# A change to a kernel

A Trainium2 kernel in raw Bass. Each change is traced through the code before it is run; then its result is given, and at the end why.

## The inputs

From the reference program:

~~~python
D_MODEL = 1024
BATCH = 1
SEQ = 512
DEPTH = 2
N_MIXERS = 2
CHUNK = 128
GMLP_WIDTH = D_MODEL
GMLP_GROUPS = 8
GMLP_GROUP_DIM = GMLP_WIDTH // GMLP_GROUPS
RWKV_HEAD = 64
RWKV_HEADS = D_MODEL // RWKV_HEAD
DECAY_LORA = 64
AAA_LORA = 64
MV_LORA = 32
GATE_LORA = 160
D_FF = 4 * D_MODEL
N_A = (DEPTH + 1) // 2
N_B = DEPTH // 2
N_VRES = max(N_B - 1, 0)
ALPHA = (2.0 * DEPTH) ** 0.25
BETA = (8.0 * DEPTH) ** -0.25
LN_EPS = 1e-5
GN_EPS = 64e-5
kernel_name = 'hybrid_gmlp_rwkv7_deepnorm_trunk'
~~~

The reference program's inputs, by name, type and shape:

~~~text
x: float32 [1, 512, 1024]
ln1_g: float32 [2, 1024]
ln1_b: float32 [2, 1024]
ln2_g: float32 [2, 1024]
ln2_b: float32 [2, 1024]
ffn_w1: float32 [2, 1024, 4096]
ffn_w2: float32 [2, 4096, 1024]
gm_w_in: float32 [1, 1024, 2048]
gm_vn_g: float32 [1, 1024]
gm_vn_b: float32 [1, 1024]
gm_ws: float32 [1, 8, 128, 128]
gm_bs: float32 [1, 8, 128]
gm_w_out: float32 [1, 1024, 1024]
rw_mu: float32 [1, 6, 1024]
rw_w_rkv: float32 [1, 3, 1024, 1024]
rw_w0: float32 [1, 1024]
rw_w1: float32 [1, 1024, 64]
rw_w2: float32 [1, 64, 1024]
rw_a0: float32 [1, 1024]
rw_a1: float32 [1, 1024, 64]
rw_a2: float32 [1, 64, 1024]
rw_g1: float32 [1, 1024, 160]
rw_g2: float32 [1, 160, 1024]
rw_k_k: float32 [1, 1024]
rw_k_a: float32 [1, 1024]
rw_r_k: float32 [1, 16, 64]
rw_gn_g: float32 [1, 1024]
rw_gn_b: float32 [1, 1024]
rw_w_o: float32 [1, 1024, 1024]
rw_v0: float32 [0, 1024]
rw_v1: float32 [0, 1024, 32]
rw_v2: float32 [0, 32, 1024]
~~~

## The kernel

This version passes the check below. Parts that the changes do not touch are left out, as marked.

~~~python
import math
from contextlib import ExitStack
import concourse.bass as bass
from concourse import mybir
P = 128
SLOTS = 4
LN_EPS = 1e-5
GN_EPS = 64e-5
BASE = 8
LEVELS = (8, 16)
Q = 32
ALU = mybir.AluOpType
# ... lines 13 to 18 left out
        self.sem, self.n = sem, 0
# ... lines 20 to 32 left out
def trunk(nc, x, ln1_g, ln1_b, ln2_g, ln2_b, ffn_w1, ffn_w2, gm_w_in, gm_vn_g, gm_vn_b, gm_ws, gm_bs,
          gm_w_out, rw_mu, rw_w_rkv, rw_w0, rw_w1, rw_w2, rw_a0, rw_a1, rw_a2, rw_g1, rw_g2, rw_k_k,
          rw_k_a, rw_r_k, rw_gn_g, rw_gn_b, rw_w_o, out):
    _, S, D = x.shape
    depth, _, FF = ffn_w1.shape
    GROUPS = gm_ws.shape[1]
    TT, KT, FT = S // P, D // P, FF // P
    ALPHA = (2.0 * depth) ** 0.25
    HALF = D // 2
# ... lines 42 to 65 left out
    SLABS = sum(s[2] for s in stream)
    first_slab, first_act, at, act_at = {}, {}, 0, 0
    for name, kind, count, _ in stream:
        first_slab[name] = at
# ... lines 70 to 73 left out
    with ExitStack() as ctx:
        here = [(nc.sbuf_base + 31) // 32 * 32]
        def sb(name, shape, dtype=F32, at=None):
            size = 4
            for s in shape[1:]:
                size *= s
            where = here[0] if at is None else at
            if at is None:
                here[0] += (size + 31) // 32 * 32
            place[name] = where
            return nc.alloc_sbuf_tensor_at(name, shape, dtype, offset=where)
        place = {}
        def sem(name):
            return ctx.enter_context(nc.semaphore(name))
        raw = sb("raw", [P, SLOTS, D])
        w_hi = sb("w_hi", [P, SLOTS, D], F32R)
        w_lo = sb("w_lo", [P, SLOTS, D], F32R)
        a_hi = sb("a_hi", [P, SLOTS, S], F32R)
        a_lo = sb("a_lo", [P, SLOTS, S], F32R)
# ... lines 93 to 99 left out
        ident = sb("ident", [P, P])
# ... lines 101 to 112 left out
        def over(name, shape):
            size = 4
            for n in shape[1:]:
                size *= n
            where, cursor[0] = cursor[0], cursor[0] + (size + 31) // 32 * 32
            assert cursor[0] <= cursor[1], name
            return sb(name, shape, at=where)
# ... lines 120 to 144 left out
        xxT = over("xxT", [P, KT, S])
        lora_mix = over("lora_mix", [P, 2, 3, S])
        mix = over("mix", [P, SLOTS, S])
        stage = over("stage", [P, 2, D])
        cursor[:] = place["xT_hi"], place["k_k"]
        early = over("early", [P, 2, 4, HALF])
        late = over("late", [P, 3, 2, HALF])
        SIG, AA, KK, RR = range(4)
        GG, VV = range(2)
        tok_ar = over("tok_ar", [P, 2, HALF])
        tok_bk = over("tok_bk", [P, 3, 2, HALF])
        A_, R_, B_, K_ = range(4)
        turned4 = over("turned4", [P, 2, PAIRS, 4, P])
        p_prev0, p_inv0, p_mid0 = (sb(name, [P, HALF], at=place["turned4"] + (PAIRS * 4 * P + m * HALF) * 4)
                                   for m, name in enumerate(("p_prev0", "p_inv0", "p_mid0")))
        kkn, scratch, k_gain = (over(name, [P, HALF]) for name in ("kkn", "scratch", "k_gain"))
# ... lines 161 to 167 stand in the diff
        B_A, B_R, K_A, K_R = range(4)
        inverse = over("inverse", [P, 2, HH, 2 * Q])
        diag, in_block, grown, grown_t, left = (over(name, [P, HH, Q]) for name in
                                                ("diag", "in_block", "grown", "grown_t", "left"))
# ... lines 172 to 183 stand in the diff
        halves = sb("halves", [P, 2])
        select = sb("select", [P, BASE])
        decays = sb("decays", [P, 3, PAIRS, 2])
        passing = sb("passing", [P, PAIRS])
        small = sb("small", [P, 11, HH])
        SQ, NORM, RNORM, YSUM, YVAR, YSTD, YR, BONUS = range(8)
        proj = nc.dram_tensor("proj", (6, TT, P, D), F32, kind="Internal").ap()
        bank = [ctx.enter_context(nc.psum_tensor(f"bank{b}", [P, S], F32)) for b in range(8)]
# ... lines 192 to 197 stand in the diff
        v_read = sem("v_read")
        x_in = [sem(f"x_in{t}") for t in range(TT)]
        gains_in, ws_arrived, bs_arrived = sem("gains_in"), sem("ws_arrived"), sem("bs_arrived")
        ident_ready, ws_masked, wsT_summed, wsT_ready = sem("ident_ready"), sem("ws_masked"), sem("wsT_summed"), sem("wsT_ready")
# ... lines 202 to 212 left out
        late_used = sem("late_used")
        y_scaled, bonus_scaled = sem("y_scaled"), sem("bonus_scaled")
        cum_summed, lx_ready, exp_ready = sem("cum_summed"), sem("lx_ready"), sem("exp_ready")
        kk_scaled, kk_squared, ss_ready, norm_ready, k_ready = (
            sem("kk_scaled"), sem("kk_squared"), sem("ss_ready"), sem("norm_ready"), sem("k_ready"))
        tok_ready, rk_ready, turned_summed, turned_ready = sem("tok_ready"), sem("rk_ready"), sem("turned_summed"), sem("turned_ready")
        gram_summed, gram_ready, base_ready = sem("gram_summed"), sem("gram_ready"), sem("base_ready")
        spread_ready, replicated, base_linked = sem("spread_ready"), sem("replicated"), sem("base_linked")
        diag_ready, level_ready, level_summed, left_ready, level_grown, corner_ready, placed = (
            sem("diag_ready"), sem("level_ready"), sem("level_summed"), sem("left_ready"), sem("level_grown"),
            sem("corner_ready"), sem("placed"))
# ... lines 224 to 228 left out
        y_summed, s_summed = sem("y_summed"), sem("s_summed")
        yc_ready, yq_ready, yvar_ready, ystd_ready, yr_ready, bonus_ready = (
            sem("yc_ready"), sem("yq_ready"), sem("yvar_ready"), sem("ystd_ready"), sem("yr_ready"),
            sem("bonus_ready"))
        prep_linked, end_linked, pool_linked, rk_scaled = (
            sem("prep_linked"), sem("end_linked"), sem("pool_linked"), sem("rk_scaled"))
        y_turned, yT_ready = [sem("y_turned0"), sem("y_turned1")], [sem("yT_ready0"), sem("yT_ready1")]
        STEPS = 2 * TT
# ... lines 237 to 239 left out
        def gram_banks(n, g=0):
            return (K_GRAM if g else GRAM) if n.i else (0, 1, 2, 3)
        def decay_banks(n):
# ... lines 243 to 249 stand in the diff
            for i in range(STEPS):
                iteration(Step(i), Step(i - 1) if i else None, Step(i + 1) if i + 1 < STEPS else None,
                          Step(i - 2) if i > 1 else None)
        block = ctx.enter_context(nc.Block())
        @block.sync
        def _(sp):
            def load(name, source, i, j):
                n0 = first_slab[name]
                if n0 + j >= SLOTS or not isinstance(i, int) or i > 0:
                    sp.wait_ge(w_lo_ready, i * SLOTS + (n0 + j - SLOTS + 1))
                dst = raw[:, j, :]
                if KIND[name] == "columns":
                    dst = dst.rearrange("p (k c) -> p k c", c=P)
                sp.dma_start(dst, source(i * SLOTS + j)).then_inc(raw_in[j], 16)
            def load_early(t, half):
                sp.dma_start(early[:, half, :, :],
# ... lines 266 to 272 left out
            for name, _, count, source in stream:
                if count == KT:
                    for i in range(count // SLOTS):
                        for j in range(SLOTS):
# ... lines 277 to 279 left out
                            if (name, i, j) == ("rw_out", 0, 1):
# ... lines 281 to 288 left out
                                for step in range(2, STEPS + 2):
                                    if step < STEPS:
                                        sp.wait_ge(tok_ready, 4 * (step - 1))
                                        sp.wait_ge(rk_ready, step - 1)
                                        load_early(step // 2, step % 2)
                                    if step > 4:
                                        sp.wait_ge(late_used, step - 4)
                                        load_late(step - 2)
                                sp.wait_ge(y_summed, STEPS - 1)
# ... lines 298 to 306 left out
                        if (name, i) == ("key", 0):
                            sp.wait_ge(slab_used, first_slab["key"])
# ... lines 309 to 316 left out
                else:
                    for j in range(SLOTS):
                        load(name, source, 0, j)
                    if name == "down0":
                        sp.wait_ge(slab_used, first_slab["down0"])
# ... lines 322 to 351 left out
        def _(pool):
            nc.gpsimd.memset(ident[:], 0.0).then_inc(pool_done, 1)
# ... lines 354 to 356 left out
            def low_weights(i, j):
                pool.wait_ge(w_hi_ready, i * SLOTS + (j + 1))
                nc.gpsimd.tensor_tensor(w_lo[:, j, :], raw[:, j, :], w_hi[:, j, :].bitcast(F32),
                                        ALU.subtract).then_inc(w_lo_ready, 1)
            def low_groups(first, end):
                with pool.Fori(first, end) as i:
                    for j in range(SLOTS):
                        low_weights(i, j)
# ... lines 365 to 371 left out
            done = Tally(pool_done)
            done.n = 1
            def then(instruction):
                pool.wait_ge(pool_done, done.inc(instruction))
# ... lines 376 to 405 left out
            pool.wait_ge(a_lo_ready, first_act["key"] + 2)
# ... lines 407 to 424 left out
            def scale_k(n):
                now, gain = early[:, n.half], k_a[:, n.half * HALF:(n.half + 1) * HALF]
# ... lines 427 to 431 left out
                if n.i == 0:
# ... lines 433 to 435 left out
                    nc.gpsimd.tensor_tensor(now[:, KK, :], now[:, KK, :], k_gain[:], ALU.add).then_inc(k_ready, 1)
# ... lines 437 to 441 left out
                nc.gpsimd.tensor_tensor(now[:, KK, :], now[:, KK, :], k_gain[:], ALU.mult).then_inc(k_ready, 1)
            def bonus_terms(n):
                half, col = n.half, slice(n.half * HALF, (n.half + 1) * HALF)
                pool.wait_ge(early_in[half], n.loaded())
                pool.wait_ge(k_ready, n.nth(1, 1))
                if n.i:
                    pool.wait_ge(bonus_ready, n.i)
# ... lines 449 to 451 left out
                nc.gpsimd.tensor_tensor(rk[:], rk[:], r_k[:, col], ALU.mult).then_inc(rk_ready, 1)
                pool.wait_ge(rk_ready, n.nth(1, 1))
            def finish(s):
                half, col, now = s.half, slice(s.half * HALF, (s.half + 1) * HALF), yc[:, s.i % 2, :]
# ... lines 456 to 464 left out
                nc.gpsimd.tensor_tensor(y_tok[:, s.t, col], now, late[:, s.i % 3, GG, :], ALU.mult
                                        ).then_inc(late_used, 1)
                pool.wait_ge(late_used, s.nth(1, 1))
# ... lines 468 to 478 left out
            pool.wait_ge(a_lo_ready, first_act["value"] + KT)
            scale_k(Step(0))
            then(nc.gpsimd.memset(start[:], 0.0))
            pool.wait_ge(slab_used, first_slab["rw_out"])
            then(nc.gpsimd.memset(inverse[:], 0.0))
            nc.gpsimd.tensor_scalar(k_rest[:], k_a[:], -1.0, 1.0, ALU.mult, ALU.add).then_inc(zeroed, 1)
            pool.wait_ge(zeroed, 1)
            for z in range(2):
# ... lines 487 to 495 stand in the diff
                act.wait_ge(x_ready if q > 1 else v_ready, max(q - 1, 1) * TT)
                nc.scalar.dma_start(gains[:, 0, :], g.partition_broadcast(P).rearrange("p a n -> p (a n)")
                                    ).then_inc(gains_in, 16)
                nc.scalar.dma_start(gains[:, 1, :], b.partition_broadcast(P).rearrange("p a n -> p (a n)")
                                    ).then_inc(gains_in, 16)
            def round_weights(i, j, n0):
                n0, j = n0 + j // SLOTS * SLOTS, j % SLOTS
                act.wait_ge(raw_in[j], i * 16 + 16 * (n0 // SLOTS + 1))
                if not isinstance(i, int) or n0 + i * SLOTS >= SLOTS:
                    act.wait_ge(slab_used, i * SLOTS + (n0 + j - SLOTS + 1))
                nc.scalar.activation(w_hi[:, j, :], raw[:, j, :], ACT.Copy).then_inc(w_hi_ready, 1)
            AHEAD = 2
            def ahead(i, j, n0):
                if isinstance(i, int) and n0 + i * SLOTS + j + AHEAD >= SLABS:
                    return
                round_weights(i, j + AHEAD, n0)
            def row_product(name, count, source, wait_source=None, begun=0):
                n0 = first_slab[name]
                def left(i, j):
                    if isinstance(i, int) and i * SLOTS + j < begun:
                        return
                    if wait_source is not None:
                        wait_source(i * SLOTS + j)
                    nc.scalar.activation(a_hi[:, j, :], source(i * SLOTS + j), ACT.Copy).then_inc(a_hi_ready, 1)
# ... lines 520 to 567 left out
            nc.scalar.activation(a_hi[:, 0, :], xT[:, 0, PAD:], ACT.Copy).then_inc(a_hi_ready, 1)
            round_weights(0, 1, 0)
            row_product("v", KT, lambda k: xT[:, k, PAD:], begun=1)
            for t in range(TT):
                if t < TT - 1:
                    act.wait_ge(tile_summed, t + 1)
                else:
                    next_weights("v", KT)
                    act.wait_ge(slab_used, first_slab["u"])
# ... lines 577 to 579 left out
            for f in range(KT):
# ... lines 581 to 584 left out
                if f == KT - 1:
                    for k in range(2):
                        act.wait_ge(gated, 2 * k + 2)
                        nc.scalar.activation(a_hi[:, k, :], gatedT[:, k, :], ACT.Copy).then_inc(a_hi_ready, 1)
                act.wait_ge(slab_used, n0 + f + 1)
                nc.scalar.activation(uT[:, f, :], bank[f % SLOTS][:], ACT.Gelu).then_inc(bank_read, 1)
                if f == 3:
                    for h in range(2):
                        act.wait_ge(wsT_summed, h + 1)
                        nc.scalar.activation(wsT[:, 4 * h:4 * h + 4, :], bank[6 + h][:].rearrange("p (g t) -> p g t", t=P),
                                             ACT.Copy).then_inc(wsT_ready, 1)
# ... lines 596 to 601 left out
            def mlp(layer):
                n0 = first_slab[f"up{layer}"]
                def up_body(i, j, further=True):
                    act.wait_ge(slab_used, i * SLOTS + (n0 + j + 1))
# ... lines 606 to 629 left out
            def projected(u, t, function, weights=None):
# ... lines 631 to 637 left out
                nc.scalar.dma_start(proj[(SIG, AA, 4 + GG, KK, RR, 4 + VV)[u], t], stage[:, z % 2, :]).then_inc(stage_out[z % 2], 16)
            def square_kk(n):
                act.wait_ge(kk_scaled, n.nth(1, 1))
                nc.scalar.activation(scratch[:], kkn[:], ACT.Square).then_inc(kk_squared, 1)
# ... lines 642 to 653 left out
            def turned_pairs(n):
                for p in range(PAIRS):
                    act.wait_ge(turned_summed, n.nth(PAIRS, p + 1))
                    nc.scalar.activation(turned4[:, n.half, p].rearrange("p a t -> p (a t)"), bank[gram_banks(n)[p]][:],
                                         ACT.Copy).then_inc(turned_ready, 1)
            products = ("key", "receptance", "value")
            def left_operand(u, k):
                act.wait_ge(x_mixed, u * KT + k + 1)
                act.wait_ge(a_hi_ready, first_act["key"] + 2)
                nc.scalar.activation(a_hi[:, k % SLOTS, :], mix[:, k % SLOTS, :], ACT.Copy).then_inc(a_hi_ready, 1)
# ... lines 664 to 667 left out
            for u, name in enumerate(products):
# ... lines 669 to 679 left out
                for t in range(TT):
                    if t < TT - 1:
                        act.wait_ge(tile_summed, row_products.index(name) * (TT - 1) + t + 1)
                    else:
# ... lines 684 to 686 left out
                        act.wait_ge(slab_used, n0 + KT)
# ... lines 688 to 701 left out
            def copy_xa(s):
                if s.i == 0:
                    for z in range(2):
                        act.wait_ge(stage_out[z], 16 * 6 * TT // 2)
                act.wait_ge(x_summed, s.nth(1, 1))
                nc.scalar.activation(xs[TOP, :], bank[X_BANK][TOP, :], ACT.Copy).then_inc(chain_copied, 1)
            def copy_ua(s):
                act.wait_ge(ua_summed, s.nth(1, 1))
                nc.scalar.activation(us[TOP, :], bank[U_BANK][TOP, :], ACT.Copy).then_inc(chain_copied, 1)
            def copy_xb(s):
                act.wait_ge(x_carried, s.nth(1, 1))
                nc.scalar.activation(xs[BOTTOM, :], bank[X_BANK][BOTTOM, :], ACT.Copy).then_inc(chain_copied, 1)
            def copy_ub(s):
                act.wait_ge(ub_summed, s.nth(1, 1))
                nc.scalar.activation(us[BOTTOM, :], bank[U_BANK][BOTTOM, :], ACT.Copy).then_inc(chain_copied, 1)
# ... lines 717 to 720 left out
            def copy_corner(q):
# ... lines 722 to 725 left out
                for m in (0, 2):
                    nc.scalar.activation(inverse[quadrant(m), q.half, :, Q:2 * Q],
                                         bank[LEVEL][quadrant(m), HH * Q:].rearrange("p (h c) -> p h c", c=Q), ACT.Copy
                                         ).then_inc(corner_ready, 1)
            def square_y(s):
                act.wait_ge(yc_ready, s.nth(1, 1))
                nc.scalar.activation(y_square[:], yc[:, s.i % 2, :], ACT.Square).then_inc(yq_ready, 1)
            def of_head(ap, h):
                return ap[:, h * N:(h + 1) * N]
            def scale_y(s):
                act.wait_ge(yr_ready, s.nth(1, 1))
                for h in range(HH):
                    now = of_head(yc[:, s.i % 2, :], h)
                    last = nc.scalar.activation(now, now, ACT.Copy, scale=small[:, YR, h:h + 1])
                last.then_inc(y_scaled, 1)
            def scale_bonus(s):
                act.wait_ge(late_in[s.i % 3], s.loaded_late())
                act.wait_ge(bonus_ready, s.nth(1, 1))
                if s.i:
                    act.wait_ge(late_used, s.i)
                for h in range(HH):
                    last = nc.scalar.activation(of_head(bonus_v, h), of_head(late[:, s.i % 3, VV, :], h), ACT.Copy,
                                                scale=small[:, BONUS + s.i % 4, h:h + 1])
                last.then_inc(bonus_scaled, 1)
            def pass_state(s, pairs):
                if s.i + 2 >= STEPS:
# ... lines 752 to 754 left out
                for p in pairs:
                    for e in range(2):
                        own = slice(e * N, (e + 1) * N)
                        last = nc.scalar.activation(start[own, s.half, p, own], bank[ROWS][own, p * N:(p + 1) * N],
# ... lines 759 to 764 stand in the diff
            def iteration(q, s, n, before):
                copy_diagonal(q)
                if s:
                    copy_xa(s)
                if n:
                    square_kk(n)
                if before:
                    scale_bonus(before)
                if s:
# ... lines 774 to 779 stand in the diff
                if s:
                    copy_ub(s)
                if before:
                    std_y(before)
# ... lines 784 to 789 left out
                    pass_state(s, range(0, PAIRS - 1))
                copy_left(q, 2)
                if s:
# ... lines 793 to 839 stand in the diff
            ahead(1, 0, first_slab["rw_out"])
            left_y(4)
            left_y(5)
            left_y(6)
            ahead(1, 1, first_slab["rw_out"])
            left_y(7)
            finish_norm("rw_out", KT, 3, 3, True)
# ... lines 847 to 850 left out
        def _(dve):
            done = Tally(dve_done)
            def then(instruction):
                dve.wait_ge(dve_done, done.inc(instruction))
            then(nc.vector.memset(xT[:, :, 0:PAD], 0.0))
# ... lines 856 to 858 left out
            def low_of(i, j, m0, source):
                dve.wait_ge(a_hi_ready, i * SLOTS + (m0 + j + 1))
                nc.vector.tensor_tensor(a_lo[:, j, :], source(i * SLOTS + j), a_hi[:, j, :].bitcast(F32),
                                        ALU.subtract).then_inc(a_lo_ready, 1)
# ... lines 863 to 871 left out
            def normalise(y, var_before, result, between=None, add=None, by_half=False):
# ... lines 873 to 885 left out
                for n, part in enumerate(parts):
                    then(nc.vector.scalar_tensor_tensor(y[:, part], y[:, part], mean_var[:, 0:1], gains[:, 0, part],
                                                        ALU.subtract, ALU.mult))
                    nc.vector.scalar_tensor_tensor(y[:, part], y[:, part], rstd[:, 0:1], gains[:, 1, part],
                                                   ALU.mult, ALU.add).then_inc(x_half if n + 1 < len(parts) else result, 1)
            def residual_norm(name, which, times, split=True):
                dve.wait_ge(gains_in, 32 * (which + 2))
                product = row_products.index(name)
                for t in range(TT):
                    def add(h):
# ... lines 896 to 902 left out
                        else:
                            dve.wait_ge(slab_used, first_slab[name] + COUNT[name])
# ... lines 905 to 923 left out
            def split_x(t, times):
# ... lines 925 to 928 left out
                for h in range(2):
                    k = slice(4 * h, 4 * h + 4)
                    nc.vector.tensor_tensor(xT_lo[:, k, here], src[:, k, :], xT_hi[:, k, here].bitcast(F32),
                                            ALU.subtract).then_inc(xT_split, 1)
# ... lines 933 to 1011 left out
            def by_head(ap):
                return ap.rearrange("p (h n) -> p h n", n=N)
            def per_head(k):
                return small[:, k, :].unsqueeze(2).broadcast_to([P, HH, N])
# ... lines 1016 to 1049 left out
            def decay_k(n):
                now = early[:, n.half]
# ... lines 1052 to 1054 left out
            def decay_r(n):
                now = early[:, n.half]
# ... lines 1057 to 1072 left out
            def centre_y(s):
# ... lines 1074 to 1076 left out
                dve.wait_ge(y_summed, s.nth(1, 1))
                end_link(s, 1, nc.vector.tensor_reduce(small[:, YSUM, :], by_head(bank[Y_BANK][:]), AX.X, ALU.add))
                end_link(s, 2, nc.vector.tensor_scalar(small[:, YSUM, :], small[:, YSUM, :], 1.0 / N, None, ALU.mult))
                if s.i >= 2:
                    dve.wait_ge(late_used, s.i - 1)
# ... lines 1082 to 1088 left out
            def rstd_y(s):
# ... lines 1090 to 1092 left out
                nc.vector.reciprocal(small[:, YR, :], small[:, YSTD, :]).then_inc(yr_ready, 1)
# ... lines 1094 to 1099 left out
            def mask_grams(n, g):
                for b in range(PAIRS):
# ... lines 1102 to 1104 left out
                    nc.vector.tensor_tensor(gram[:, n.half, h:h + 3:2, 2 * g:2 * g + 2, :],
                                            bank[gram_banks(n, g)[b]][:].rearrange("p (e a t) -> p e a t", e=2, a=2),
                                            keep_before[:].unsqueeze(1).broadcast_to([P, 2, 2, P]),
                                            ALU.mult).then_inc(gram_ready, 1)
            def spread_rows(q):
# ... lines 1110 to 1113 left out
                nc.vector.tensor_tensor(spread[:].rearrange("p (j h c) -> p j h c", j=FAR, h=HH),
                                        block_n[:, :, 1:].unsqueeze(1).broadcast_to([P, FAR, HH, FAR]),
                                        select[:, 0:FAR].unsqueeze(2).unsqueeze(3).broadcast_to([P, FAR, HH, FAR]),
                                        ALU.mult).then_inc(spread_ready, 1)
            def invert_blocks(q):
                dve.wait_ge(replicated, q.nth(1, 1))
# ... lines 1120 to 1174 left out
            first_step, last_step = Step(0), Step(STEPS - 1)
# ... lines 1176 to 1183 left out
            then(nc.vector.tensor_reduce(select[:], ident[:].rearrange("p (m j) -> p j m", j=BASE), AX.X, ALU.add))
            for c in range(BASE):
                here = select[:, c:c + 1].broadcast_to([P, HH])
                then(nc.vector.tensor_copy(terms[:, :, c, c], here))
                if c == 0:
                    then(nc.vector.tensor_copy(block_inv[:, :, 0], here))
            mask_grams(first_step, 0)
            dve.wait_ge(slab_used, first_slab["rw_out"])
            mask_grams(first_step, 1)
# ... lines 1193 to 1217 stand in the diff
            residual_norm("down1", 3, None)
        @block.tensor
        def _(pe):
# ... lines 1221 to 1234 stand in the diff
                nc.tensor.matmul(bank[2 * t + h][:], a_hi[:, j, tok], w_hi[:, j, col], start=False, stop=False)
                nc.tensor.matmul(bank[2 * t + h][:], a_hi[:, j, tok], w_lo[:, j, col], start=False, stop=False)
                return nc.tensor.matmul(bank[2 * t + h][:], a_lo[:, j, tok], w_hi[:, j, col], start=False, stop=stop)
            def row_product(name, count, turning=None, bank_free=None, split_turns=False,
                            first_tiles=range(TT), begun=False, between=None):
                n0, m0 = first_slab[name], first_act[name]
                def arrived(i, j):
                    pe.wait_ge(w_hi_ready, i * SLOTS + (n0 + j + 1))
                    pe.wait_ge(w_lo_ready, i * SLOTS + (n0 + j + 1))
                    pe.wait_ge(a_hi_ready, i * SLOTS + (m0 + j + 1))
                    pe.wait_ge(a_lo_ready, i * SLOTS + (m0 + j + 1))
                def group(i, start):
                    for j in range(SLOTS):
                        arrived(i, j)
                        for t in first_tiles if start and j == 0 else range(TT):
                            if start and j == 0 and bank_free is not None:
                                bank_free(t)
                            last = row_tile(j, t, start and j == 0, False)
                        last.then_inc(slab_used, 1)
# ... lines 1254 to 1258 left out
                for t in range(TT):
                    if name in normed and t > 0:
                        for h in range(2):
                            for j in range(SLOTS):
                                last = half_tile(j, t, h, j == SLOTS - 1)
                                if t == TT - 1 and h == 1:
                                    last.then_inc(slab_used, 1)
# ... lines 1266 to 1272 left out
                    for j in range(SLOTS):
# ... lines 1274 to 1276 left out
                        if t == TT - 1:
                            last.then_inc(slab_used, 1)
# ... lines 1279 to 1285 left out
            def column_slab(i, j, n0, tokens=slice(0, S), used=True):
                pe.wait_ge(w_hi_ready, i * SLOTS + (n0 + j + 1))
                pe.wait_ge(w_lo_ready, i * SLOTS + (n0 + j + 1))
                for k in range(KT):
                    col = slice(k * P, (k + 1) * P)
# ... lines 1291 to 1295 left out
                if used:
                    last.then_inc(slab_used, 1)
# ... lines 1298 to 1324 left out
            for f in range(KT):
# ... lines 1326 to 1330 left out
                if f == 2:
# ... lines 1332 to 1338 left out
                    nc.tensor.transpose(bank[5][:, 0:6 * KT], mu_rows[:], ident[0:6 * KT, 0:6 * KT]).then_inc(mu_turned, 1)
# ... lines 1340 to 1470 left out
            def replicate(q):
# ... lines 1472 to 1474 left out
                nc.tensor.matmul(bank[ROWS][:, 0:ROW_COLS], keep_block[:], spread[:], start=True, stop=True
                                 ).then_inc(replicated, 1)
# ... lines 1477 to 1482 left out
            def level_left(q, level):
                if level == 0:
                    pe.wait_ge(base_ready, q.nth(1, 1))
                    pe.wait_ge(corner_ready, q.nth(2, 0))
# ... lines 1487 to 1527 left out
            def u_top(s):
                pe.wait_ge(chain_copied, s.nth(4, 1))
                pe.wait_ge(placed, s.nth(4, 4))
                pe.wait_ge(corner_ready, s.nth(2, 2))
# ... lines 1532 to 1566 left out
            def y_known(s):
                if s.i:
                    pe.wait_ge(yc_ready, s.i)
                if s.i + 1 < STEPS:
                    pe.wait_ge(gram_ready, HH * (s.i + 1) + 6)
                for p in range(PAIRS):
                    nc.tensor.matmul(bank[Y_BANK][:, p * P:(p + 1) * P], turned4[:, s.half, p, R_, :], start[:, s.half, p, :],
                                     start=p == 0, stop=False, skip_group_check=True)
                    for h in (2 * p, 2 * p + 1):
                        nc.tensor.matmul(head(bank[Y_BANK], h), gram[:, s.half, h, K_R, :],
                                         head(late[:, s.i % 3, VV, :], h), start=False, stop=False,
                                         skip_group_check=True)
            def y_rest(s):
                pe.wait_ge(chain_copied, s.nth(4, 4))
                for h in range(HH):
# ... lines 1582 to 1587 stand in the diff
                if n and s:
                    log_decays(n)
                replicate(q)
                if n and not s:
# ... lines 1592 to 1597 stand in the diff
                if s:
                    u_bottom(s)
# ... lines 1600 to 1605 stand in the diff
                level_right(q, 1)
                if n:
                    turn_ab(n)
                corner_left(q)
                if n:
                    turn_rk(n)
                corner_right(q)
                if n:
                    interactions(n, 0)
                    interactions(n, 1)
# ... lines 1616 to 1657 stand in the diff
        "gm_bs", "gm_w_out", "rw_mu", "rw_w_rkv", "rw_w0", "rw_w1", "rw_w2", "rw_a0", "rw_a1", "rw_a2", "rw_g1",
        "rw_g2", "rw_k_k", "rw_k_a", "rw_r_k", "rw_gn_g", "rw_gn_b", "rw_w_o"]
def kernel(**inputs):
    import numpy as np
# ... lines 1662 to 1673 left out
~~~

## The check

Each version is built for the chip and then run in the instruction-level simulator with its race detector on. The run must end, and the outputs must be finite and agree with the reference within bounds. A version can fail by a data race, a semaphore race, a deadlock, NaN or inf, wrong values, a read of memory that it has not written, or a refusal by the build. The simulator fills memory that was never written with NaN and refuses most reads of bytes that still belong to an earlier tile.

## Change 1, to the kernel above

~~~diff
--- before.py
+++ after.py
@@ -161,7 +161,7 @@
         block_n = over("block_n", [P, HH, BASE])
         block_inv = over("block_inv", [P, HH, BASE])
         terms = over("terms", [P, HH, BASE, BASE])
-        xs, y_square, bonus_v = (over(name, [P, HALF]) for name in ("xs", "y_square", "bonus_v"))
+        xs, y_square, us = (over(name, [P, HALF]) for name in ("xs", "y_square", "us"))
         yc = over("yc", [P, 2, HALF])
         cursor[:] = place["raw"] + D * 4, place["x_tok"]
         gram = over("gram", [P, 2, HH, 4, P])
@@ -172,12 +172,17 @@
         level_m = [over(f"level_m{b}", [P, HH, Q]) for b in LEVELS]
         rk = over("rk", [P, HALF])
         spread = over("spread", [P, ROW_COLS])
-        us, p_mid, p_inv, p_prev = (over(name, [P, HALF]) for name in ("us", "p_mid", "p_inv", "p_prev"))
+        bonus_v, p_mid, p_inv, p_prev = (over(name, [P, HALF]) for name in ("bonus_v", "p_mid", "p_inv", "p_prev"))
         k_rest = over("k_rest", [P, D])
         assert cursor[0] <= cursor[1] - TT * D * 4
         cursor[0] = cursor[1] - TT * D * 4
         y_tok = over("y_tok", [P, TT, D])
-        yT = sb("yT", [P, KT, S], at=place["early"])
+        yT = sb("yT", [P, KT, S], at=place["tok_ar"])
+        spare = sb("spare", [P, 4, D], F32R, at=place["early"])
+        spare_kk = sb("spare_kk", [P, D], F32R, at=place["kkn"])
+        out_hi = (w_hi[:, 0, :], spare[:, 0, :], spare[:, 1, :], spare_kk[:])
+        out_lo = (spare[:, 2, :], spare[:, 3, :], w_lo[:, 2, :], w_lo[:, 3, :])
+        DONE = (TT - 1) * P
         gn = sb("gn", [P, 2, D], at=place["gains"])
         mu = sb("mu", [P, 6, KT])
         mu_rows = sb("mu_rows", [6 * KT, P])
@@ -192,6 +197,7 @@
         raw_in = [sem(f"raw_in{j}") for j in range(SLOTS)]
         w_hi_ready, w_lo_ready, slab_used = sem("w_hi_ready"), sem("w_lo_ready"), sem("slab_used")
         a_hi_ready, a_lo_ready = sem("a_hi_ready"), sem("a_lo_ready")
+        a_hi_begun, a_lo_begun = sem("a_hi_begun"), sem("a_lo_begun")
         tile_summed, half_summed, x_half = sem("tile_summed"), sem("half_summed"), sem("x_half")
         bank_read = sem("bank_read")
         squared = sem("squared")
@@ -243,7 +249,7 @@
             return (CUM, LEVEL) if n.i else (0, 1)
         def exponents(n):
             return (p_prev, p_inv, p_mid) if n.i else (p_prev0, p_inv0, p_mid0)
-        TURN_BANK = (0, 1, 4, 2, 3, 0, 1, 7)
+        TURN_BANK = (2, 2, 3, 3, 4, 4, 6, 7)
         def quadrant(m):
             return slice(Q * m, Q * (m + 1))
         def steps(iteration):
@@ -487,9 +493,20 @@
                 pool.wait_ge(stage_out[z], 16 * 6 * TT // 2)
             bonus_terms(Step(0))
             steps(iteration)
+            def low_out(j):
+                pool.wait_ge(w_hi_ready, first_slab["rw_out"] + j + 1)
+                if j < 2:
+                    pool.wait_ge(tok_ready, 4 * STEPS)
+                else:
+                    pool.wait_ge(corner_ready, 2 * STEPS)
+                nc.gpsimd.tensor_tensor(out_lo[j], raw[:, j, :], out_hi[j].bitcast(F32), ALU.subtract
+                                        ).then_inc(w_lo_ready, 1)
+            low_out(0)
             finish(Step(STEPS - 2))
+            for j in range(1, SLOTS):
+                low_out(j)
             pool.wait_ge(y_summed, STEPS)
-            low_groups(first_slab["rw_out"] // SLOTS, SLABS // SLOTS)
+            low_groups(first_slab["rw_out"] // SLOTS + 1, SLABS // SLOTS)
         @block.scalar
         def _(act):
             def load_gains(q, g, b):
@@ -759,6 +776,11 @@
                                                     ACT.Copy, scale=passing[own, p:p + 1])
                 if PAIRS - 1 in pairs:
                     last.then_inc(start_ready, 1)
+            def turned_y(t, h):
+                act.wait_ge(y_turned[h], t + 1)
+                nc.scalar.activation(yT[:, 4 * h:4 * h + 4, t * P:(t + 1) * P],
+                                     bank[TURN_BANK[2 * t + h]][:].rearrange("p (k t) -> p k t", t=P), ACT.Copy
+                                     ).then_inc(yT_ready[h], 1)
             def std_y(s):
                 act.wait_ge(yvar_ready, s.nth(1, 1))
                 nc.scalar.activation(small[:, YSTD, :], small[:, YVAR, :], ACT.Sqrt).then_inc(ystd_ready, 1)
@@ -774,6 +796,9 @@
                     copy_ua(s)
                 if n:
                     decays_of(n)
+                else:
+                    for t in range(TT - 1):
+                        turned_y(t, 0)
                 if s:
                     copy_xb(s)
                 copy_left(q, 0)
@@ -793,47 +818,58 @@
                     pass_state(s, range(PAIRS - 1, PAIRS))
                 if n:
                     turned_pairs(n)
+                else:
+                    for t in range(TT - 2):
+                        turned_y(t, 1)
                 copy_corner(q)
                 if s:
                     square_y(s)
             steps(iteration)
             last_step = Step(STEPS - 1)
+            def round_out(j):
+                act.wait_ge(raw_in[j], 16 * (first_slab["rw_out"] // SLOTS + 1))
+                act.wait_ge(y_summed, STEPS - 1)
+                act.wait_ge(tok_ready, 4 * STEPS)
+                act.wait_ge(rk_ready, STEPS)
+                nc.scalar.activation(out_hi[j], raw[:, j, :], ACT.Copy).then_inc(w_hi_ready, 1)
+            def left_begun(k):
+                act.wait_ge(yT_ready[0], TT - 1)
+                act.wait_ge(bonus_ready, STEPS)
+                act.wait_ge(replicated, STEPS)
+                act.wait_ge(tok_ready, 4 * STEPS)
+                if k:
+                    act.wait_ge(late_used, STEPS - 1)
+                nc.scalar.activation(a_hi[:, k, 0:DONE], yT[:, k, 0:DONE], ACT.Copy).then_inc(a_hi_begun, 1)
+            def left_rest(k):
+                nc.scalar.activation(a_hi[:, k, DONE:S], yT[:, k, DONE:S], ACT.Copy).then_inc(a_hi_ready, 1)
+            def left_y(k):
+                nc.scalar.activation(a_hi[:, k % SLOTS, :], yT[:, k, :], ACT.Copy).then_inc(a_hi_ready, 1)
+            round_out(0)
+            left_begun(0)
+            copy_xa(last_step)
             std_y(Step(STEPS - 2))
+            turned_y(2, 1)
+            copy_ua(last_step)
             scale_bonus(Step(STEPS - 2))
+            round_out(1)
+            copy_xb(last_step)
             scale_y(Step(STEPS - 2))
-            def turned_y(t, h):
-                act.wait_ge(y_turned[h], t + 1)
-                nc.scalar.activation(yT[:, 4 * h:4 * h + 4, t * P:(t + 1) * P],
-                                     bank[TURN_BANK[2 * t + h]][:].rearrange("p (k t) -> p k t", t=P), ACT.Copy
-                                     ).then_inc(yT_ready[h], 1)
-            copy_xa(last_step)
-            ahead(KT // SLOTS - 1, AHEAD, first_slab["value"])
-            turned_y(0, 0)
-            turned_y(0, 1)
-            copy_ua(last_step)
-            turned_y(1, 0)
-            turned_y(1, 1)
-            copy_xb(last_step)
-            turned_y(2, 0)
-            turned_y(2, 1)
             copy_ub(last_step)
+            round_out(2)
+            left_begun(1)
+            left_begun(2)
+            round_out(3)
+            left_begun(3)
+            square_y(last_step)
+            std_y(last_step)
             turned_y(3, 0)
             act.wait_ge(yT_ready[0], TT)
+            for k in range(SLOTS):
+                left_rest(k)
             act.wait_ge(y_summed, STEPS)
-            def left_y(k):
-                nc.scalar.activation(a_hi[:, k % SLOTS, :], yT[:, k, :], ACT.Copy).then_inc(a_hi_ready, 1)
-            left_y(0)
-            square_y(last_step)
-            ahead(KT // SLOTS - 1, AHEAD + 1, first_slab["value"])
-            left_y(1)
-            std_y(last_step)
-            ahead(0, 0, first_slab["rw_out"])
-            left_y(2)
-            ahead(0, 1, first_slab["rw_out"])
-            left_y(3)
+            ahead(0, 2, first_slab["rw_out"])
             turned_y(3, 1)
             act.wait_ge(yT_ready[1], TT)
-            ahead(0, 2, first_slab["rw_out"])
             ahead(0, 3, first_slab["rw_out"])
             act.wait_ge(late_used, STEPS)
             load_gains(3, ln1_g[1:2], ln1_b[1:2])
@@ -1193,25 +1229,34 @@
             steps(iteration)
             def low_y(k):
                 low_of(k // SLOTS, k % SLOTS, first_act["rw_out"], lambda k: yT[:, k, :])
+            def low_part(k, tokens, ready, done):
+                dve.wait_ge(*ready)
+                nc.vector.tensor_tensor(a_lo[:, k, tokens], yT[:, k, tokens], a_hi[:, k, tokens].bitcast(F32),
+                                        ALU.subtract).then_inc(done, 1)
             variance_y(Step(STEPS - 2))
+            dve.wait_ge(k_ready, STEPS)
+            low_part(0, slice(0, DONE), (a_hi_begun, 1), a_lo_begun)
             rstd_y(Step(STEPS - 2))
+            for k in range(1, SLOTS):
+                low_part(k, slice(0, DONE), (a_hi_begun, k + 1), a_lo_begun)
             centre_y(last_step)
             half, col = last_step.half, slice(last_step.half * HALF, (last_step.half + 1) * HALF)
             dve.wait_ge(gn_in, 32)
             dve.wait_ge(late_used, STEPS - 1)
-            then(nc.vector.tensor_tensor(by_head(bonus_v[:]), by_head(late[:, last_step.i % 3, VV, :]), per_head(BONUS + last_step.i % 4),
+            now, bonus = yc[:, last_step.i % 2, :], xs[:]
+            then(nc.vector.tensor_tensor(by_head(bonus), by_head(late[:, last_step.i % 3, VV, :]), per_head(BONUS + last_step.i % 4),
                                          ALU.mult))
-            low_y(0)
             variance_y(last_step)
-            low_y(1)
             rstd_y(last_step)
             dve.wait_ge(yr_ready, STEPS)
-            then(nc.vector.tensor_tensor(by_head(yc[:, last_step.i % 2, :]), by_head(yc[:, last_step.i % 2, :]), per_head(YR), ALU.mult))
-            then(nc.vector.tensor_tensor(yc[:, last_step.i % 2, :], yc[:, last_step.i % 2, :], gn[:, 0, col], ALU.mult))
-            then(nc.vector.tensor_tensor(yc[:, last_step.i % 2, :], yc[:, last_step.i % 2, :], gn[:, 1, col], ALU.add))
-            then(nc.vector.tensor_tensor(yc[:, last_step.i % 2, :], yc[:, last_step.i % 2, :], bonus_v[:], ALU.add))
-            nc.vector.tensor_tensor(y_tok[:, TT - 1, col], yc[:, last_step.i % 2, :], late[:, last_step.i % 3, GG, :], ALU.mult).then_inc(late_used, 1)
-            for k in range(2, KT):
+            then(nc.vector.tensor_tensor(by_head(now), by_head(now), per_head(YR), ALU.mult))
+            then(nc.vector.tensor_tensor(now, now, gn[:, 0, col], ALU.mult))
+            then(nc.vector.tensor_tensor(now, now, gn[:, 1, col], ALU.add))
+            then(nc.vector.tensor_tensor(now, now, bonus, ALU.add))
+            nc.vector.tensor_tensor(y_tok[:, TT - 1, col], now, late[:, last_step.i % 3, GG, :], ALU.mult).then_inc(late_used, 1)
+            for k in range(SLOTS):
+                low_part(k, slice(DONE, S), (a_hi_ready, first_act["rw_out"] + k + 1), a_lo_ready)
+            for k in range(SLOTS, KT):
                 low_y(k)
             residual_norm("rw_out", 2, 3)
             mlp(1, KT + FT)
@@ -1221,14 +1266,13 @@
             def slab_arrived(n):
                 pe.wait_ge(w_hi_ready, n + 1)
                 pe.wait_ge(w_lo_ready, n + 1)
-            def row_tile(j, t, start, stop):
+            def row_tile(j, t, start, stop, hi=None, lo=None):
                 tok = slice(t * P, (t + 1) * P)
-                for a, ws in ((a_hi, (w_hi, w_lo)), (a_lo, (w_hi,))):
-                    for w in ws:
-                        for h in range(2):
-                            last = nc.tensor.matmul(bank[2 * t + h][:], a[:, j, tok], w[:, j, h * HALF:(h + 1) * HALF],
-                                                    start=start and a is a_hi and w is w_hi,
-                                                    stop=stop and a is a_lo)
+                hi, lo = (w_hi[:, j, :], w_lo[:, j, :]) if hi is None else (hi, lo)
+                for m, (a, w) in enumerate(((a_hi, hi), (a_hi, lo), (a_lo, hi))):
+                    for h in range(2):
+                        last = nc.tensor.matmul(bank[2 * t + h][:], a[:, j, tok], w[:, h * HALF:(h + 1) * HALF],
+                                                start=start and m == 0, stop=stop and m == 2)
                 return last
             def half_tile(j, t, h, stop):
                 tok, col = slice(t * P, (t + 1) * P), slice(h * HALF, (h + 1) * HALF)
@@ -1582,6 +1626,14 @@
                     last = nc.tensor.matmul(head(bank[Y_BANK], h), gram[:, s.half, h, B_R, :], head(us, h), start=False,
                                             stop=True, skip_group_check=True)
                 last.then_inc(y_summed, 1)
+            def turn_y(t, h):
+                pe.wait_ge(late_used, 2 * t + h + 1)
+                if h and t < TT - 1:
+                    pe.wait_ge(yT_ready[0], t + 1)
+                for k in range(4):
+                    last = nc.tensor.transpose(bank[TURN_BANK[2 * t + h]][:, k * P:(k + 1) * P],
+                                               y_tok[:, t, (4 * h + k) * P:(4 * h + k + 1) * P], ident[:])
+                last.then_inc(y_turned[h], 1)
             def iteration(q, s, n, before):
                 if s:
                     x_product(s)
@@ -1592,6 +1644,9 @@
                     log_decays(n)
                 if s:
                     u_top(s)
+                    if not n:
+                        for t in range(TT - 1):
+                            turn_y(t, 0)
                     y_known(s)
                     x_carry(s)
                 level_left(q, 0)
@@ -1600,6 +1655,9 @@
                 level_right(q, 0)
                 if s:
                     state_change(s)
+                if not n:
+                    for t in range(TT - 2):
+                        turn_y(t, 1)
                 level_left(q, 1)
                 if s:
                     y_rest(s)
@@ -1616,42 +1674,38 @@
             pe.wait_ge(proj_read, 8 * 6 - 2)
             steps(iteration)
             last_step = Step(STEPS - 1)
-            def turn_y(t, h):
-                pe.wait_ge(late_used, 2 * t + h + 1)
-                for k in range(4):
-                    last = nc.tensor.transpose(bank[TURN_BANK[2 * t + h]][:, k * P:(k + 1) * P],
-                                               y_tok[:, t, (4 * h + k) * P:(4 * h + k + 1) * P], ident[:])
-                last.then_inc(y_turned[h], 1)
             x_product(last_step)
+            turn_y(2, 1)
+            def rows_out(j, t):
+                slab_arrived(first_slab["rw_out"] + j)
+                pe.wait_ge(a_hi_begun, j + 1)
+                pe.wait_ge(a_lo_begun, j + 1)
+                if t < TT - 1:
+                    pe.wait_ge(yT_ready[1], t + 1)
+                else:
+                    pe.wait_ge(a_hi_ready, first_act["rw_out"] + j + 1)
+                    pe.wait_ge(a_lo_ready, first_act["rw_out"] + j + 1)
+                return row_tile(j, t, j == 0, False, out_hi[j], out_lo[j])
             pe.wait_ge(placed, 4 * STEPS)
             pe.wait_ge(corner_ready, 2 * STEPS)
-            turn_y(0, 0)
-            turn_y(0, 1)
             u_top(last_step)
-            turn_y(1, 0)
-            turn_y(1, 1)
+            rows_out(0, 1)
             y_known(last_step)
             x_carry(last_step)
-            pe.wait_ge(yT_ready[0], 1)
-            pe.wait_ge(yT_ready[1], 1)
-            turn_y(2, 0)
-            turn_y(2, 1)
+            rows_out(0, 0)
             u_bottom(last_step)
             y_rest(last_step)
+            for j in range(1, SLOTS):
+                rows_out(j, 1)
+                rows_out(j, 0)
+            for j in range(SLOTS):
+                rows_out(j, 2)
             turn_y(3, 0)
-            for j in range(SLOTS):
-                slab_arrived(first_slab["rw_out"] + j)
-                pe.wait_ge(a_hi_ready, first_act["rw_out"] + j + 1)
-                pe.wait_ge(a_lo_ready, first_act["rw_out"] + j + 1)
-                for t in range(TT - 1):
-                    if j == 0:
-                        pe.wait_ge(yT_ready[0], t + 1)
-                        pe.wait_ge(yT_ready[1], t + 1)
-                    row_tile(j, t, j == 0, False)
             turn_y(3, 1)
+            pe.wait_ge(yT_ready[0], TT)
             pe.wait_ge(yT_ready[1], TT)
             for j in range(SLOTS):
-                row_tile(j, TT - 1, j == 0, False).then_inc(slab_used, 1)
+                rows_out(j, TT - 1).then_inc(slab_used, 1)
             row_product("rw_out", KT, 2, split_turns=True, begun=True)
             mlp(1, 2, 4 * TT, KT + FT, None)
 _INS = ["x", "ln1_g", "ln1_b", "ln2_g", "ln2_b", "ffn_w1", "ffn_w2", "gm_w_in", "gm_vn_g", "gm_vn_b", "gm_ws",
~~~

### Trace

1. The hunks in order.
- `us` and `bonus_v` swap regions; both are `[P, HALF]`.
- `yT` moves from `early` to `tok_ar`. New F32R aliases: `spare` on `early`, `spare_kk` on `kkn`. Also `out_hi`, `out_lo`, `DONE` = 384.
- New semaphores `a_hi_begun`, `a_lo_begun`.
- `TURN_BANK` becomes (2,2,3,3,4,4,6,7).
- Pool: `low_out(0..3)` replaces the first `rw_out` low group.
- ACT: `turned_y` enters the last iteration; `round_out`, `left_begun`, `left_rest` are added; four `ahead` calls go.
- DVE: `low_part`; the last bonus goes into `xs`.
- PE: `row_tile` takes `hi`, `lo`; `turn_y` enters the last iteration; `rows_out` is added.

2. Numbers. TT=4, KT=8, STEPS=8, HALF=512, HH=8, PAIRS=4; n0 = `first_slab["rw_out"]`, m0 = `first_act["rw_out"]`. In the last iteration q=7, s=6, n=None, before=5.

3. Byte map from `early`. `early` is 2·4·512·4 = 16384 B, and `spare` is 4·1024·4 = 16384 B, an exact cover. `spare[0]`, `spare[1]` lie on half 0 (SIG/AA, KK/RR); `spare[2]`, `spare[3]` lie on half 1. `late` is the next 12288 B and stays untouched. `tok_ar` is 4096 B and `tok_bk` 12288 B, so `yT` (16384 B) covers both exactly. `yT[:, k]` is 2048 B: k=0,1 is `tok_ar`, k=2,3 is `tok_bk` slot 0, k=4,5 slot 1, k=6,7 slot 2. `spare_kk` (4096 B) covers `kkn` and `scratch`.

4. Do the counts still add up?
- `w_hi_ready`: four `round_out` replace the four removed `ahead` calls (slabs n0..n0+3). `ahead(0,2)`, `(0,3)`, `(1,0)`, `(1,1)` give n0+4..n0+7.
- `w_lo_ready`: four `low_out`, then groups from n0/4+1.
- `a_hi_ready`: four `left_rest` plus `left_y(4..7)` make 8. `a_lo_ready` likewise makes 4+4.
- `yT_ready[h]` and `y_turned[h]` each reach 4, in t order on their engines.
All totals match the old constants.

5. Can the last iteration deadlock? `turn_y(t,0)` waits `late_used` ≥ 1, 3, 5, which is finish(0..4), due by iteration 6. `turn_y(t,1)` for t=0,1 waits 2, 4 and `yT_ready[0]` ≥ 1, 2. ACT issues `turned_y(0..2,0)` after `copy_ua(6)`, and PE issues the turns after `u_top(6)` and before `x_carry(6)`, which `copy_xb` needs, so the orders agree. `turn_y(2,1)` needs finish(5), whose `scale_bonus(5)` and `std_y(5)` sit inside iteration 7. The place of Pool's `finish` in its iteration is left out.

6. Can the tail deadlock?
- ACT `round_out(0)` waits `y_summed` ≥ 7, from `y_rest(6)` inside the iteration.
- `rows_out(0,1)` needs `low_out(0)`, `a_lo_begun` ≥ 1 and `yT_ready[1]` ≥ 2, none of which depends on later PE work.
- `left_begun(1)` waits `late_used` ≥ 7, finish(6); `scale_bonus(6)` and `scale_y(6)` precede it on ACT, `rstd_y(6)` precedes the later `low_part` on DVE, and `low_out(0)` needs only `round_out(0)`.
- `centre_y(7)` follows `low_part(3)`, which needs `left_begun(3)`; ACT reaches that before `square_y(7)`.
- `turn_y(3,1)` needs `late_used` = 8 from DVE, issued before the `DONE:S` parts.
No cycle appears.

7. PSUM banks, first turns. Banks 2, 3, 4 each carry two turns. `if h and t < TT - 1: pe.wait_ge(yT_ready[0], t + 1)` holds the second write until ACT has read the first. `rows_out(0,1)` writes banks 2, 3, which held turns (0,·) and (1,·); `yT_ready[1]` ≥ 2 covers (1,1), and ACT's FIFO puts the other three reads before it. `rows_out(j,2)` writes banks 4, 5 after `yT_ready[1]` ≥ 3. Banks 6, 7 are rewritten after both `yT_ready` reach 4.

8. Do those banks clash with the chain? X_BANK, U_BANK, Y_BANK, ROWS, LEVEL, CUM and GRAM are defined in lines left out. The old code turned into 0, 1, 4, 2, 3 during the last chain, after waiting `placed` and `corner_ready`, so X, U and Y are among 5–7. `rows_out(0,0)` on banks 0, 1 follows those same waits. `rows_out(0,2)` on bank 5 and `turn_y(3,0)` on bank 6 follow `y_rest(7)`, whose `chain_copied` ≥ 32 closes X and U reads. If Y_BANK were 5, the write would meet `centre_y(7)`. `turn_y(3,0)` waits only `late_used` ≥ 7, so Y_BANK = 6 would collide; the value is not printed. Whether banks 2, 3, 4 are free of LEVEL and ROWS within iteration 7 is also not printed. With n=None no gram or decay is written there.

9. Are `tok_ar` and `tok_bk` free when `turned_y(t,0)` writes k=0..3? `tok_ar` for step 7 is read by the turns in iteration 6, before `turn_y` on PE, and `y_turned` orders it. `tok_bk` has three slots; by step % 3, slot 0 belongs to step 6, perhaps read by `state_change(6)`, which PE calls after `turn_y(0..2,0)` in the same iteration. That would be overwritten early if the slot index is `i % 3`. The slot index and the operands of `state_change` are left out. `pass_state` has `if s.i + 2 >= STEPS:`, so the state of step 6 is not passed on, and a matching skip in `state_change` would remove the read. The lines shown do not decide it.

10. The `early` aliases. `round_out` waits `tok_ready` ≥ 32 and `rk_ready` ≥ 8, covering the DVE decays and Pool's `bonus_terms`. `low_out(0,1)` write half 1 after `tok_ready` ≥ 32, and `w_hi_ready` carries `rk_ready`. `round_out(3)` writes `kkn`/`scratch` behind the same waits. `out_hi[0]`, `out_lo[2]`, `out_lo[3]` use `w_hi` slot 0 and `w_lo` slots 2, 3 behind `y_summed` ≥ 7 and `corner_ready` ≥ 16. `ahead(0,2)` rewrites `w_hi` slot 0 after `slab_used` ≥ n0+1, raised by `rows_out(0,3)`, the last reader.

11. Same-engine reads. `left_begun` reads `yT[:, k<4, 0:384]` after `yT_ready[0]` ≥ 3. `left_rest` follows `yT_ready[0]` ≥ 4. `low_part` waits on the matching `a_hi` count. `left_y(4..7)` rewrite `a_hi` slots behind `ahead` calls whose `slab_used` waits reach n0+1 to n0+4 in step; DVE's reads precede those increments through `a_lo_ready`.

12. `bonus = xs[:]`. The last readers `u_top`, `u_bottom` precede `y_rest(7)` on PE, and `centre_y(7)` waits `y_summed` ≥ 8 before the write. `bonus_v` now lies in the raw/weight overlay; its last reader is finish(6), and `left_begun(k>0)` waits `late_used` ≥ 7 before writing `a_hi`. `us` in its new place is written by `copy_ua` after `copy_xa(0)`'s `stage_out` waits.

13. Legality. All new matmul operands are F32R in SBUF, Pool touches no PSUM, and `start` is set only for j=0, m=0 once per bank.

14. Weighing. No printed line shows a fault certain on any schedule. The open points are `tok_bk` slot 0 against `state_change(6)` and the unprinted bank numbers. The riskiest printed access is the double use of banks 2–4, closed by `pe.wait_ge(yT_ready[0], t + 1)` and the `yT_ready[1]` wait in `rows_out`. The forecast is a pass, with a data race the likeliest alternative.

Verdict before the run: it passes the check (chance of passing: 57 in 100).

### Result

The version deadlocked.

~~~text
DeadlockException: Deadlock detected!
simulate(): machine quiescent with 12 timeline(s) still parked — deadlock:
  Core 0: PE waits for ACT, ACT waits for PE.
  The program has branches, so an instruction said to be still to come may never run.
  Core 0: PE is stuck at I-9545 (EventSemaphore, just before kernel.py:1274): yT_ready1 (Sem214) is 3 and must be >= 4. ACT I-2422 (Activation, kernel.py:781) would add 1, but comes 1 instruction after I-2420, where ACT is stuck.
  Core 0: ACT is stuck at I-2420 (Activation, kernel.py:523): slab_used (Sem106) is 112 and must be >= 113. PE I-9553 (Matmult, kernel.py:1274) would add 1, but comes 8 instructions after I-9545, where PE is stuck; 27 more instructions would add to it.
  Core 0: PL is stuck at I-1084 (TensorTensor, kernel.py:365): w_hi_ready (Sem104) is 116 and must be >= 117. ACT I-2420 (Activati
~~~

## Trying a fix

PE waits for `yT_ready1` ≥ 4 and has 3; the fourth comes from ACT's `turned_y(3, 1)`, I-2422. ACT is stuck before it at I-2420, line 523, wanting `slab_used` ≥ 113 with 112. The change put `ahead(0, 2, ...)` ahead of `turned_y(3, 1)`: it rounds slab n0+4 into slot 0 and waits for n0+1, so n0 is 112. Only `rows_out(0, 3)` raises that count, and PE issues it after `pe.wait_ge(yT_ready[1], TT)`. Pool, at 116 of 117 on `w_hi_ready`, wants the same rounding; its line is cut off. ACT must copy the turn before it waits for slot 0. Moving `ahead` restores the old order; PE's wait must stay, since banks 6 and 7 are rewritten there. The other `ahead` calls already follow the turn.

~~~diff
--- before.py
+++ after.py
@@ -868,7 +868,7 @@
                 left_rest(k)
             act.wait_ge(y_summed, STEPS)
-            ahead(0, 2, first_slab["rw_out"])
             turned_y(3, 1)
             act.wait_ge(yT_ready[1], TT)
+            ahead(0, 2, first_slab["rw_out"])
             ahead(0, 3, first_slab["rw_out"])
             act.wait_ge(late_used, STEPS)
~~~

`turn_y(3, 1)` already precedes PE's blocked wait, so ACT can raise `yT_ready[1]` to 4. PE then issues `rows_out(0, 3)`, which raises `slab_used` to 113 and releases `ahead(0, 2)`. No count or space total changes, and slot 0 keeps its guard. The remaining risk is a fault after this point that the deadlock hid, such as a race between the aliased `early` or `yT` bytes and the following normalisation, whose lines are partly left out. Chance of passing: 82 in 100.

The patched version passed the check.

The run confirms that moving `ahead(0, 2, ...)` behind the last turn ends the deadlock; the patched version was not run on a chip. The patch cures the fault and gives up no overlap, since the call could not complete where it stood. By the printed waits, moving `turned_y(3, 1)` alone above it would do too; that was not run. "Only `rows_out(0, 3)` raises that count" is too strong: it raises it first, and "27 more instructions would add to it".

## Why change 1 failed

The rule comes from the code: a `wait_ge` blocks everything behind it in that engine's stream, so a wait must not stand before an instruction that its own release depends on. Before the change, `ahead(0, 2, ...)` stood after the last turn and its wait, and that order protected it. The Trainium skill, "Debugging Trainium Hangs", names an unsatisfiable set of semaphore waits as a cause of hangs, so a chip would hang too (not run).

The trace in hindsight. Step 6's closing "No cycle appears" is false: it never visited `ahead(0, 2, ...)`, the one call the diff moved across `turned_y(3, 1)`. Its bullet "`turn_y(3,1)` needs `late_used` = 8 from DVE" stopped at PE's turn and never asked whether ACT could reach the copy. Step 10 held the other half: "`ahead(0,2)` rewrites `w_hi` slot 0 after `slab_used` ≥ n0+1, raised by `rows_out(0,3)`". It read that wait as protection and assumed it could be met. Step 14's "No printed line shows a fault certain on any schedule" is therefore false. Step 4's totals recount correctly but say nothing of order. Step 7's bank points stand, bank 4 included: `turn_y(2, 1)` waits `yT_ready[0]` ≥ 3, which covers the read of turn (2,0). The open points of steps 8 and 9 (bank numbers, `tok_bk` slot 0) are unchanged in the patched version, and the simulator raised neither.

To carry over. When a call with a wait hidden in a helper (`ahead` → `round_weights` → `slab_used`) is moved earlier in an engine's stream, find the instruction that raises the awaited count and list every wait before it on its engine. None may depend, directly or through another engine, on an instruction that now stands behind the call.
